# A change to a kernel

A Trainium2 kernel in raw Bass. Each change is traced through the code before it is run; then its result is given, and at the end why.

## The inputs

From the reference program:

~~~python
D_MODEL = 1024
BATCH = 1
SEQ = 128
DEPTH = 4
DEC_BATCH = 1
DEC_SEQ = 128
PAST_LEN = 128
GRID_W = 64
N_MIXERS = 3
N_DN = (DEPTH + 2) // 3
N_SC = (DEPTH + 1) // 3
N_NA = DEPTH // 3
N_DENSE = (DEPTH + 1) // 2
N_MOE = DEPTH // 2
DN_DK = 128
DN_DV = 128
DN_HEADS = D_MODEL // DN_DK
DN_CONV = 3
DN_CHUNK = 64
SC_CONV = 3
NA_HD = 64
NA_HEADS = D_MODEL // NA_HD
WIN_H = 8
WIN_W = 16
NA_QB = WIN_W
NA_KB = 2 * WIN_W
D_FF = 2816
N_EXPERTS = 8
TOP_K = 2
D_FF_EXPERT = 1408
EPS = 1e-6
NEG_INF = -1e30
kernel_name = "hybrid_diffusion_trunk_step"
~~~

## The kernel

This version passes the check below. Parts that the changes do not touch are left out, as marked.

~~~python
from contextlib import ExitStack
import numpy as np
import concourse.bass as bass
from concourse import mybir
ALU = mybir.AluOpType
ACT = mybir.ActivationFunctionType
AX = mybir.AxisListType
F32 = mybir.dt.float32
P = 128
DM = 1024
KC = DM // P
T = 128
# ... lines 13 to 17 left out
DFF, DFE, NE, TOP_K = 2816, 1408, 8, 2
# ... lines 19 to 22 left out
SLOTS = 11
SLOT = 3072
SCR = 3
LEV = 6
HB = 64
# ... lines 28 to 34 stand in the diff
C_CAP = C_RK + NE * NE
NCONST = C_CAP + 2 * P
def shape_constants():
    c = np.zeros((P, NCONST), np.float32)
# ... lines 39 to 79 left out
class Plan:
    def __init__(self):
        self.first, self.slot, self.before, self.arrived = [], [], [], []
        self.scratch, self.scratch_before, self.moe_slot, self.moe_before = {}, {}, {}, {}
        self.ada = {}
        holder, landed, ptr, held, k = [None] * SLOTS, [0] * SLOTS, 0, [], 0
        def add(n, dmas):
# ... lines 87 to 122 left out
PLAN = Plan()
DN_LAYERS = [l for l in range(DEPTH) if KIND[l] == "dn"]
def trunk(nc, a, outs):
    y_p, y_s, new_dn, new_k, new_v = outs
    with ExitStack() as ctx:
# ... lines 128 to 134 left out
        cst = sb("cst", [P, NCONST])
# ... lines 136 to 140 left out
        tick = sb("tick", [P, 1])
        work = sb("work", [P, 10240])
        wab = sb("wab", [P, KC, 32])
        rout = sb("rout", [P, KC, NE])
# ... lines 145 to 151 stand in the diff
        tri = [cst[:, C_TF:C_TF + P], cst[:, C_TB:C_TB + P]]
        blk64 = cst[:, C_BLK:C_BLK + P]
        identc = cst[:, C_IDC:C_IDC + HB]
        def level(l):
            v = cst[:, C_LEV + 2 * l * HB:C_LEV + (2 * l + 2) * HB].rearrange("p (d n) -> p d n", d=2)
            return v[:, :, None, :].to_broadcast([P, 2, 2, HB])
        def wk(off, *dims):
            n = int(np.prod(dims))
            assert off + n <= 10240
            v = work[:, off:off + n]
            if len(dims) == 1:
                return v
            names = "abcd"[:len(dims)]
            return v.rearrange("p (%s) -> p %s" % (" ".join(names), " ".join(names)),
                               **dict(zip(names, dims)))
# ... lines 167 to 176 left out
        W1, W2, W3, W4 = 2048, 4096, 6144, 8192
        xtok = wk(0, 2, DM)
        prow = wk(2048, 9, P)
        gate_s = wk(W1, 3, NT)
# ... lines 181 to 203 stand in the diff
        qT, kT, zT = wk(W1, KC, NT), wk(W2, KC, NT), wk(W3, KC, NT)
        vtok = wk(W4, H, 2, P)
        ktok = hT[:, 0:4, :].rearrange("p a b -> p (a b)").rearrange("p (h n) -> p h n", h=H)
        na_bias = wk(W3, NH, P)
# ... lines 208 to 215 left out
        kv_out, y_out = sem("kv_out"), sem("y_out")
        unit_done = sem("unit_done")
        p_pro, p_ss, p_gu, p_ab, p_at = (sem("p_" + n) for n in ("pro", "ss", "gu", "ab", "at"))
# ... lines 219 to 223 left out
        d_chain, d_pro, d_x, d_h, d_prod, d_act, d_mix, d_conv, d_l2, d_vt, d_kt, d_ct = (
# ... lines 225 to 227 left out
        d_dec, d_qd, d_m, d_r0, d_v = (sem("d_" + n) for n in ("dec", "qd", "m", "r0", "v"))
        d_loc, d_max, d_p, d_pt = (sem("d_" + n) for n in ("loc", "max", "p", "pt"))
        a_chain, a_pro, a_sq, a_rs, a_h, a_pj, a_sl, a_silu, a_l2sq, a_l2n, a_l2r, a_gate = (
            sem("a_" + n) for n in ("chain", "pro", "sq", "rs", "h", "pj", "sl", "silu", "l2sq", "l2n", "l2r", "gate"))
        a_dec, a_qe, a_ut, a_y, a_z, a_o = (sem("a_" + n) for n in ("dec", "qe", "ut", "y", "z", "o"))
        a_cp, a_exp, a_pt, a_mix = (sem("a_" + n) for n in ("cp", "exp", "pt", "mix"))
# ... lines 234 to 242 stand in the diff
        SL0 = {0: 0, 3: 12}
        L20 = {0: 0, 2: 12, 3: 20}
        VT0, KT0 = {0: 0, 2: 4, 3: 8}, {0: 0, 2: 2, 3: 4}
# ... lines 246 to 251 left out
        GATE, UP, GATE_D, UP_D = [0, 4, 6], [1, 5, 7], 2, 3
        PG, PU = [0, 2, 0], [1, 3, 1]
# ... lines 254 to 258 left out
        def spread(pairs, x, n):
            at = n * pairs + x
# ... lines 261 to 263 left out
        def sv(i, *dims):
            n = int(np.prod(dims))
            v = sm[:, i, 0:n]
            if len(dims) == 1:
                return v
            names = "abcd"[:len(dims)]
            return v.rearrange("p (%s) -> p %s" % (" ".join(names), " ".join(names)),
                               **dict(zip(names, dims)))
        DTB, EXPA, U_, BCP, MAX0, AU, EX, LN1, EB, G_, B1, BETA, GC, TG, EG, KD, NEG_EG, BKD = range(18)
        LG, CMB, MX4, GQ, SEL, MX = range(18, 24)
# ... lines 274 to 284 left out
        def ROWS512(l, core=False):
# ... lines 286 to 300 left out
        def _(sp):
# ... lines 302 to 304 left out
            done = [0]
# ... lines 306 to 324 left out
            def panel(n, w, n0, width):
                slot_free(n)
                dst = ring[:, PLAN.slot[n], 0:KC * width].rearrange("p (k n) -> p k n", k=KC)
# ... lines 328 to 341 left out
            for l in range(DEPTH):
# ... lines 343 to 381 left out
                if l % 2 == 0:
# ... lines 383 to 385 left out
                    with sp.Fori(1, DFF // DFE) as it:
                        for j in range(SLOTS):
                            sp.wait_ge(unit_done, it * SLOTS + (n0 + j - SLOTS + 1))
                            dense(it, j)
                else:
                    for j in range(SLOTS):
                        if PLAN.moe_before[l][j]:
# ... lines 393 to 399 stand in the diff
                            if j in GU_FREE:
                                sp.wait_ge(moe["p_gu"], (done[0] + r) * 6 + GU_FREE[j])
                            else:
                                sp.wait_ge(moe["p_dn"], (done[0] + r) * 4 + DN_FREE[j])
# ... lines 404 to 411 left out
        def _(po):
# ... lines 413 to 433 left out
            def dn_states(l):
# ... lines 435 to 440 left out
                for h in range(H):
                    po.wait_ge(a_o, H * i + h + 1)
                    po.dma_start(new_dn[0, j, :, h].rearrange("d k v -> k d v"), STG(l, h % 2)) \
# ... lines 444 to 468 stand in the diff
                po.dma_start(rpb_sb[3 * h:3 * h + 3, 48:79], a["na_rpb"][0, h, WIN_H - 2:WIN_H + 1, :]) \
                    .then_inc(rpb_in, 16)
            po.wait_ge(rpb_in, 16 * NH)
            po.dma_start(rpad.rearrange("r (c u) -> r c u", u=127),
                         rpb_sb[0:48, None, :].to_broadcast([48, GRID_W, 127])).then_inc(rpb_rows, 16)
# ... lines 474 to 502 left out
        def _(pe):
            def mm(out, lhsT, rhs, start=True, stop=True, **kw):
                return pe.matmul(out, lhsT, rhs, start=start, stop=stop, **kw)
# ... lines 506 to 537 left out
            def norm(s):
                for k in range(KC):
                    if k % 2 == 0:
# ... lines 541 to 546 stand in the diff
                for c in range(2):
                    for k in range(KC):
                        if s is not None and c == 0:
                            pe.wait_ge(d_h, 8 * s + k + 1)
                            pe.wait_ge(a_h, 8 * s + k + 1)
# ... lines 552 to 565 left out
            def deltanet(l):
# ... lines 567 to 645 left out
                    def f(h, p, hd, X, Y, Z):
                        pe.wait_ge(a_ut, nth(hd, lev - 1, LEV))
                        for c, r in blocks():
                            ins = mm(ps[r, X, HB * c:HB * c + HB], AT(l, p)[r, c, r], UT(l, p)[r, 0, c, :])
                        ins.then_inc(p_w, 1)
                    return f
                def s_ut(lev):
                    def f(h, p, hd, X, Y, Z):
                        pe.wait_ge(d_m, nth(hd, lev - 1, LEV - 1))
                        last = lev == LEV - 1
                        if not last:
                            for c, r in blocks():
                                mm(utps(Y, 0, c, r), UT(l, p)[r, 1, c, :], MW(l, p)[r, c, :], False, False,
                                   skip_group_check=True)
                        for c, r in blocks():
                            ins = mm(utps(Y, 1, c, r), MW(l, p)[r, c, :], UT(l, p)[r, 1, c, :], False, last,
                                     skip_group_check=True)
                        ins.then_inc(p_ut, 1)
# ... lines 664 to 711 left out
            def shortconv(l):
                u = PLAN.first[l]["in"]
                for n in range(12):
                    j, part = n // 3, n % 3
# ... lines 716 to 798 left out
                        scores(j + 1)
                    values(j)
                pe.wait_ge(a_mix, KC)
# ... lines 802 to 814 stand in the diff
                        g, k = m // 2, 4 * (m % 2) + c
                        ins = pe.transpose(ps[:, 4 + m, c * P:(c + 1) * P], hT[:, k, g * P:(g + 1) * P], ident)
# ... lines 817 to 834 stand in the diff
                    return ring[:, PLAN.moe_slot[l][j], 0:KC * width].rearrange("p (k n) -> p k n", k=KC)
                def down_rows(c):
                    j, at = (GATE_D + c, KC * DW) if c < 2 else (8 + (c - 2) // 3, (c - 2) % 3 * DM)
                    return ring[:, PLAN.moe_slot[l][j], at:at + DM]
                def landed(q, j):
                    pe.wait_ge(moe_in[j], q * (32 if j in (GATE_D, UP_D) else 16)
                               + (32 if j in (GATE_D, UP_D) else 16))
# ... lines 842 to 869 left out
                def down(q, s, first):
# ... lines 871 to 877 left out
                    for c in range(3 * s, min(3 * s + 3, 11)):
                        w = down_rows(c)
                        for b in range(STEPS):
                            x = P * (c % 3) + BLK * b if s < 3 else P * (c - 9) + CAP
                            lhsT = ma_T[:, s if s < 3 else b, x:x + BLK]
                            for g in range(4):
                                ins = mm(ps[BLK * g:BLK * (g + 1), 4 + b // 2, QUARTER * (b % 2):QUARTER * (b % 2 + 1)],
# ... lines 885 to 890 stand in the diff
                    turn(q, 0)
                    down(q, 0, first)
                    gate_up(q, 2, first)
                    turn(q, 1)
                    down(q, 1, first)
                    pe.wait_ge(moe["d_g"], q + (i + 2))
                    gather(0)
                    gather(1)
                    turn(q, 2)
                    down(q, 2, first)
                    down(q, 3, first)
                pe.wait_ge(moe["a_ht"], 2 * i + 2)
                pe.wait_ge(moe["d_ht"], 2 * i + 2)
                pe.wait_ge(moe["d_g"], q0 + (i + 1))
# ... lines 905 to 915 stand in the diff
                    pe.wait_ge(moe["d_yt"], 2 * i + g + 1)
                    for k in range(KC):
                        ins = pe.transpose(ps[:, 2 * g + k // 4, (k % 4) * P:(k % 4 + 1) * P],
                                           y_tok[:, g, k * P:(k + 1) * P], ident)
# ... lines 920 to 979 left out
        def _(act):
            chained = [0]
            def link(ins):
                chained[0] += 1
                ins.then_inc(a_chain, 1)
                act.wait_ge(a_chain, chained[0])
            def f(out, in_, fn, **kw):
                return act.activation(out, in_, fn, **kw)
# ... lines 988 to 1026 left out
            def deltanet(l):
# ... lines 1028 to 1063 left out
                def s_ut(lev):
                    def g(h, p, hd, X, Y):
                        act.wait_ge(p_ut, nth(hd, lev, LEV))
                        first = 256 if lev == LEV - 1 else 0
                        last = 256 if lev == 0 else 512
# ... lines 1069 to 1137 left out
            done = [0]
            def experts(l):
                i, q0 = l // 2, done[0]
                act.wait_ge(moe["d_lg"], i + 1)
                f(sv(CMB, 16), sv(CMB, 16), ACT.Exp).then_inc(moe["a_lg"], 1)
                for m in range(0, 4, 2):
                    act.wait_ge(moe["p_ht"], 4 * i + m + 1)
# ... lines 1145 to 1151 stand in the diff
                        act.wait_ge(moe["d_act"], q * 3 + s)
                    f(mg_s[0:CAP, DW:GW], ps[0:CAP, PG[s], DW:GW], ACT.Silu)
                    f(mg_s[:, 0:DW], ps[:, PG[s], 0:DW], ACT.Silu).then_inc(moe["a_silu"], 1)
                def turned(q, s, first):
                    act.wait_ge(moe["p_tr"], q * 3 + (s + 1))
                    if not first:
                        act.wait_ge(moe["p_dn"], q * 4)
                    f(ma_T[:, s, 0:2 * P + CAP], ps[:, 6, 0:2 * P + CAP], ACT.Copy).then_inc(moe["a_at"], 1)
# ... lines 1160 to 1171 stand in the diff
                    q = q0 + r
                    if not first:
                        output(q - 1)
                    gated(q, 0, first)
                    if not first:
                        store(q - 1, r - 1)
                    gated(q, 1, first)
                    turned(q, 0, first)
                    gated(q, 2, first)
# ... lines 1181 to 1200 stand in the diff
                    act.wait_ge(p_gu, it * SLOTS + (c0 + j + 1))
                    if not first or j >= 3:
                        act.wait_ge(d_act, it * SLOTS + (c0 + j - last_in(j) + 1))
                    f(gate_s[:, j % 3, :], ps[:, FB[j % 3], 0:NT], ACT.Silu).then_inc(a_silu, 1)
# ... lines 1205 to 1215 left out
        def _(dve):
            chained = [0]
            def link(ins):
                chained[0] += 1
                ins.then_inc(d_chain, 1)
                dve.wait_ge(d_chain, chained[0])
            tt, ts, stt, cp = dve.tensor_tensor, dve.tensor_scalar, dve.scalar_tensor_tensor, dve.tensor_copy
# ... lines 1223 to 1294 left out
            def deltanet(l):
# ... lines 1296 to 1348 left out
                def col(k, d, g, h):
                    n = (2 * d + g) * H + h
                    return sv(k, 32)[:, n:n + 1]
# ... lines 1352 to 1385 left out
                    def f(h, p, hd, X, Y, Z):
                        dve.wait_ge(p_w, nth(hd, lev - 1, LEV - 1))
                        tt(four(MW(l, p)), ps[:, X, 0:4 * HB].rearrange("p (d g n) -> p d g n", d=2, g=2), level(lev),
                           ALU.mult).then_inc(d_m, 1)
# ... lines 1390 to 1395 left out
                done = 0
                for h0 in range(0, H, 2):
                    for x, step in enumerate(steps):
                        for p in range(2):
                            step(h0 + p, p, H * i + h0 + p, 2 + 2 * p, 3 + 2 * p, 6 + p)
                        if l == 0:
# ... lines 1402 to 1407 left out
                            done = now
# ... lines 1409 to 1438 left out
            def attention(l):
# ... lines 1440 to 1463 left out
                def local(j):
# ... lines 1465 to 1471 left out
                    mx = sv(MX4, 32)[:, 8 * p:8 * p + 4]
# ... lines 1473 to 1486 left out
                for j in range(KC):
                    if j + 1 < KC:
                        local(j + 1)
                    weigh(j)
                    dve.wait_ge(p_pt, j + 1)
                    cp(PT(j % 2)[:, 1, :], ps[:, 5, 0:384]).then_inc(d_pt, 1)
# ... lines 1493 to 1499 stand in the diff
                other = lg[:, :, None, :].to_broadcast(shape)
                own = lg[:, :, :, None].to_broadcast(shape)
                tt(rk[:, 0], other, own, ALU.is_gt)
                link(tt(rk[:, 1], other, own, ALU.is_equal))
                lower = cst[:, C_RK:C_RK + 64].rearrange("p (e f) -> p e f", e=NE)
# ... lines 1505 to 1508 left out
                sel, mx = sv(SEL, 16), sv(MX, 4)
                dve.tensor_reduce(sel, rk[:, 0].rearrange("p g e f -> p (g e) f"), AX.X, ALU.add)
                link(dve.tensor_reduce(mx[:, 0:2], lg, AX.X, ALU.max))
                ts(sel, sel, float(TOP_K), None, ALU.is_lt).then_inc(moe["d_sel"], 1)
                dve.wait_ge(moe["d_sel"], i + 1)
                tt(e, lg, mx[:, 0:2, None].to_broadcast([P, 2, NE]), ALU.subtract).then_inc(moe["d_lg"], 1)
                dve.wait_ge(moe["a_lg"], i + 1)
# ... lines 1516 to 1578 stand in the diff
                dve.tensor_reduce(hi_lo[:, :, 0], col_v, AX.X, ALU.max)
                dve.tensor_reduce(hi_lo[:, :, 1], col_v, AX.X, ALU.add)
                link(dve.tensor_reduce(w_hi_lo[:, :, 1], col_w, AX.X, ALU.add))
# ... lines 1582 to 1586 left out
                ts(rows_at, hi_lo, -1.0, None, ALU.add).then_inc(moe["d_idx"], 1)
            def experts(l):
                i, q0 = l // 2, done[0]
# ... lines 1590 to 1608 stand in the diff
                    if not first:
                        dve.wait_ge(moe["p_tr"], q * 3 + (s - 2))
                    tt(ma_s[0:CAP, s, DW:GW], mg_s[0:CAP, DW:GW], ps[0:CAP, PU[s], DW:GW], ALU.mult)
                    tt(ma_s[:, s, 0:DW], mg_s[:, 0:DW], ps[:, PU[s], 0:DW], ALU.mult).then_inc(moe["d_act"], 1)
                def body(r, first):
                    q = q0 + r
                    if not first:
# ... lines 1616 to 1638 stand in the diff
                    for b in range(4):
                        dve.wait_ge(moe["p_yt"], 4 * i + 2 * g + b // 2 + 1)
                        for k in (2 * b, 2 * b + 1):
# ... lines 1642 to 1692 left out
~~~

## The check

Each version is built for the chip and then run in the instruction-level simulator with its race detector on. The run must end, and the outputs must be finite and agree with the reference within bounds. A version can fail by a data race, a semaphore race, a deadlock, NaN or inf, wrong values, a read of memory that it has not written, or a refusal by the build. The simulator fills memory that was never written with NaN and refuses most reads of bytes that still belong to an earlier tile.

## Change 1, to the kernel above

~~~diff
--- before.py
+++ after.py
@@ -28,7 +28,10 @@
 CAP, BLK, GW, DW = 96, 32, 384, 256
 STEPS, QUARTER = 3, 256
 EXTRA = 5
+NARROW = NE - 1
 COLS = NE + EXTRA + 1
+RND = NE + EXTRA
+CAND = 3 * NE
 KIND = ["dn", "sc", "na", "dn"]
 C_ID, C_ONE, C_TF, C_TB, C_BLK, C_NAM, C_IDC, C_LEV = 0, 128, 256, 384, 512, 640, 768, 832
 C_RK = C_LEV + LEV * 2 * HB
@@ -145,7 +148,7 @@
         arow = sb("arow", [P, 32])
         sm = sb("sm", [P, 24, 32])
         ps = ctx.enter_context(nc.psum_tensor("ps", [P, 8, 512], F32))
-        y_rows = nc.dram_tensor("y_rows", ((NE + EXTRA) * CAP, DM), F32, kind="Internal").ap()
+        y_rows = nc.dram_tensor("y_rows", (RND * P, DM), F32, kind="Internal").ap()
         rpad = nc.dram_tensor("rpb_rows", (NH * 3, GRID_W * 127), F32, kind="Internal").ap()
         ident = cst[:, C_ID:C_ID + P]
         ones = cst[:, C_ONE:C_ONE + P]
@@ -181,23 +184,26 @@
         act_s = wk(W1 + 768, 3, NT)
         rstd = wk(W1 + 1536, NT)
         h_tok = wk(0, 2, DM)
-        xg = wk(2048, KC, CAP)
-        ma_s, ma_T, mg_s = wk(2816, STEPS, GW), wk(3968, STEPS, GW), wk(5120, GW)
-        y_e = wk(5504, STEPS, QUARTER)
-        G_sel = wk(6272, 2, CAP)
-        y_hi, y_lo, y_tok = wk(0, 2, DM), wk(2048, 2, DM), wk(4096, 2, DM)
-        iota = wk(7680, P)
-        rk = wk(6464, 2, 2, NE * NE).rearrange("p a b (e f) -> p a b e f", e=NE)
-        slotv, combv, cand = wk(7808, 2, COLS), wk(7836, 2, COLS), wk(7864, 2, 2 * NE)
-        over = wk(7896, 2 * NE)
-        place, before_e = wk(7912, 2 * NE), wk(6720, 2, NE * NE).rearrange("p a (e f) -> p a e f", e=NE)
-        pick, picked = wk(7928, EXTRA, 2 * NE), wk(6848, 2, EXTRA * 2 * NE)
-        col_v, col_w = wk(8008, 2, COLS), wk(8036, 2, COLS)
-        hi_lo, w_hi_lo = wk(8064, 2, 2), wk(8068, 2, 2)
-        experts_f = wk(8072, COLS)
-        rows_at = wk(8086, 2, 2).bitcast(mybir.dt.uint32)
-        order_e = wk(8090, COLS).bitcast(mybir.dt.int32)
-        rounds = wk(8132, 1).bitcast(mybir.dt.int32)
+        xg = wk(2048, KC, P)
+        ma_s, ma_T, mg_s = wk(3072, STEPS, GW), wk(4480, STEPS, GW), wk(5888, GW)
+        ma_sd, ma_Td = wk(4224, DW), wk(5632, DW)
+        y_e, y_w = wk(6272, STEPS, QUARTER), wk(6272, DM)
+        G_sel = wk(7296, 2, P)
+        y_lo, y_hi, y_tok = wk(7552, 2, DM), wk(0, 2, DM), wk(2048, 2, DM)
+        pick, picked = wk(7552, RND, CAND), wk(7864, 2, RND * CAND)
+        rk = wk(8488, 2, 2, NE * NE).rearrange("p a b (e f) -> p a b e f", e=NE)
+        before_e = wk(8744, 2, NE * NE).rearrange("p a (e f) -> p a e f", e=NE)
+        raw, cand, where, taken = wk(8872, 2, NE), wk(8888, 2, CAND), wk(8936, CAND), wk(8960, CAND)
+        count, top_e, cap_e, is_top = wk(8984, NE), wk(8992, 1), wk(8993, NE), wk(9001, NE)
+        comb_c = wk(9009, 2, CAND)
+        iota = wk(9600, P)
+        slotv, combv = wk(9728, 2, COLS), wk(9756, 2, COLS)
+        col_v, col_w = wk(9784, 2, COLS), wk(9812, 2, COLS)
+        hi_lo, w_hi_lo = wk(9840, 2, 2), wk(9844, 2, 2)
+        experts_f, cap_r = wk(9848, COLS), wk(9862, COLS)
+        rows_at = wk(9876, 2, 2).bitcast(mybir.dt.uint32)
+        order_e = wk(9880, COLS).bitcast(mybir.dt.int32)
+        rounds = wk(9894, 1).bitcast(mybir.dt.int32)
         sc_b, sc_c = wk(W1, 2, 2, NT), wk(W1 + 1024, 2, 2, NT)
         sc_cu = wk(W2, 2, 2, 2, 130)
         sc_y = wk(W3, 2, 2, NT)
@@ -234,9 +240,10 @@
         o_z, filled = sem("o_z"), sem("filled")
         moe_in = [sem(f"moe_in{x}") for x in range(SLOTS)]
         moe = {n: sem(f"m_{n}") for n in
-             ("p_gu", "p_tr", "p_dn", "p_ga", "p_ht", "p_rt", "p_yt",
-              "a_silu", "a_at", "a_y", "a_xg", "a_ht", "a_lg", "a_hi",
-              "d_act", "d_y", "d_g", "d_xg", "d_ht", "d_sel", "d_np", "d_lg", "d_idx", "d_yt", "y_out", "o_all", "y_in0", "y_in1")}
+             ("p_gu", "p_tr", "p_dn", "p_ga", "p_ht", "p_rt", "p_yt", "p_gd", "p_td",
+              "a_silu", "a_at", "a_y", "a_xg", "a_ht", "a_lg", "a_lo", "a_sd", "a_td",
+              "d_act", "d_y", "d_g", "d_xg", "d_ht", "d_sel", "d_np", "d_lg", "d_idx", "d_yt", "d_ad", "y_out", "o_all", "o_but",
+              "lo_in", "hi_in0", "hi_in1")}
         ctx.enter_context(nc.allow_non_contiguous_dma("weight panels and small parameters"))
         PE_STEPS, AT_STEP = 16, [0, 1, 3, 5, 7, 9, 11, 14]
         PJ0 = {0: 0, 1: 16, 2: 24, 3: 36}
@@ -393,7 +400,8 @@
                             free(*PLAN.moe_before[l][j])
                         expert(0, j)
                     sp.wait_ge(moe["d_np"], l // 2 + 1)
-                    n_more = sp.value_load(rounds[0:1, 0:1], min_val=NE - 1, max_val=NE - 1 + EXTRA)
+                    n_last = sp.value_load(rounds[0:1, 0:1], min_val=1, max_val=1 + EXTRA)
+                    n_more = sp.snap(n_last + (NARROW - 1))
                     with sp.Fori(0, n_more) as r:
                         e = sp.value_load(order_e[0:1, bass.ds(r + 1, 1)], min_val=0, max_val=NE - 1)
                         for j in (0, 1, 4, 5, 2, 3, 6, 7, 8, 9, 10):
@@ -444,25 +452,30 @@
                         .then_inc(state_out[h % 2], 16)
             dn_small(0)
             po.memset(tick[0:1, :], 0.0).then_inc(moe["y_out"], 64)
-            for x in range(4):
-                po.dma_start(y_rows[NE * CAP + 120 * x:NE * CAP + 120 * (x + 1), :], a["x_prompt"][0, 0:120, :]) \
-                    .then_inc(filled, 16)
+            for x in range(RND):
+                r0 = CAP if x < NARROW else 0
+                po.dma_start(y_rows[P * x + r0:P * (x + 1), :], a["x_prompt"][0, r0:P]).then_inc(filled, 16)
             done = [0]
             def experts(l):
                 i, q0 = l // 2, done[0]
                 po.wait_ge(moe["d_np"], i + 1)
-                n_more = po.value_load(rounds[0:1, 0:1], min_val=NE - 1, max_val=NE - 1 + EXTRA)
-                done[0] = po.snap(q0 + n_more + 1)
+                n_last = po.value_load(rounds[0:1, 0:1], min_val=1, max_val=1 + EXTRA)
+                done[0] = po.snap(q0 + n_last + NARROW)
+                def fetch(dst, x, landed):
+                    for g in range(2):
+                        po.indirect_dma_start(dst[:, g, :], None, y_rows,
+                                              bass.IndirectOffsetOnAxis(ap=rows_at[:, g, x:x + 1], axis=0)) \
+                            .then_inc(landed[g], 16)
+                po.wait_ge(moe["y_out"], done[0] * 64)
+                po.tensor_tensor(tick[0:1, :], iota[0:1, 0:1], iota[0:1, 0:1], ALU.mult).then_inc(moe["o_but"], 1)
+                po.wait_ge(moe["d_idx"], i + 1)
+                po.wait_ge(moe["o_but"], i + 1)
+                po.wait_ge(filled, 16 * RND)
+                fetch(y_lo, 1, [moe["lo_in"]] * 2)
                 po.wait_ge(moe["y_out"], done[0] * 64 + 64)
                 po.tensor_tensor(tick[0:1, :], iota[0:1, 0:1], iota[0:1, 0:1], ALU.mult).then_inc(moe["o_all"], 1)
-                po.wait_ge(moe["d_idx"], i + 1)
                 po.wait_ge(moe["o_all"], i + 1)
-                po.wait_ge(filled, 64)
-                for g in range(2):
-                    for dst, x in ((y_hi, 0), (y_lo, 1)):
-                        po.indirect_dma_start(dst[:, g, :], None, y_rows,
-                                              bass.IndirectOffsetOnAxis(ap=rows_at[:, g, x:x + 1], axis=0)) \
-                            .then_inc(moe[f"y_in{g}"], 16)
+                fetch(y_hi, 0, [moe["hi_in0"], moe["hi_in1"]])
             po.memset(rpb_sb[0:48, :], 0.0).then_inc(o_z, 1)
             po.wait_ge(o_z, 1)
             for h in range(NH):
@@ -541,6 +554,8 @@
                         pe.wait_ge(a_sq, 4 * s + k // 2 + 1)
                     ins = mm(ps[:, 7, 0:NT], ones, hT[:, k, :], k == 0, k == KC - 1)
                 ins.then_inc(p_ss, 1)
+                for _ in range(6):
+                    mm(ps[:, 6, 0:2 * P], ident, cst[:, C_TF:C_TF + 2 * P])
             def project(n, b, rhs, s=None):
                 arrive(n)
                 w = ring[:, PLAN.slot[n], 0:KC * 256].rearrange("p (k n) -> p k n", k=KC)
@@ -802,13 +817,14 @@
             done = [0]
             def experts(l):
                 s, i, q0 = 2 * l + 1, l // 2, done[0]
-                pe.wait_ge(d_h, 8 * s + 8)
-                pe.wait_ge(a_h, 8 * s + 8)
+                mm(ps[:, 1, 0:P], ones, tri[0])
                 pe.wait_ge(small_in, SMALL[l] + (16 if l == 3 else 0))
-                for g in range(2):
-                    for k in range(KC):
+                for k in range(KC):
+                    pe.wait_ge(d_h, 8 * s + k + 1)
+                    pe.wait_ge(a_h, 8 * s + k + 1)
+                    for g in range(2):
                         ins = mm(ps[:, 2, 8 * g:8 * g + 8], hT[:, k, g * P:(g + 1) * P], rout[:, k, :],
-                                 k == 0, k == KC - 1)
+                                 k == 0 and g == 0, k == KC - 1, skip_group_check=True)
                 ins.then_inc(moe["p_rt"], 1)
                 for m in range(4):
                     for c in range(4):
@@ -817,18 +833,15 @@
                     ins.then_inc(moe["p_ht"], 1)
                 pe.wait_ge(moe["d_sel"], i + 1)
                 sel = sv(SEL, 2, NE)
-                mm(ps[:, 3, 0:8], tri[0], sel[:, 0, :])
-                mm(ps[:, 3, 8:16], tri[0], sel[:, 1, :], True, False)
-                mm(ps[:, 3, 8:16], ones, sel[:, 0, :], False, True)
-                mm(ps[:, 3, 16:24], ones, sel[:, 0, :], True, False)
-                mm(ps[:, 3, 16:24], ones, sel[:, 1, :], False, True)
-                mm(ps[:, 3, P:2 * P], ones, tri[0]).then_inc(moe["p_rt"], 1)
-                pe.wait_ge(moe["d_np"], i + 1)
+                mm(ps[:, 3, 0:16], tri[0], sv(SEL, 16), True, False, skip_group_check=True)
+                mm(ps[:, 3, 8:16], ones, sel[:, 0, :], False, True, skip_group_check=True).then_inc(moe["p_rt"], 1)
+                mm(ps[:, 0, 0:8], ones, sel[:, 0, :], True, False)
+                mm(ps[:, 0, 0:8], ones, sel[:, 1, :], False, True).then_inc(moe["p_rt"], 1)
                 def gather(half):
                     for c in range(4):
                         k = 4 * half + c
                         for g in range(2):
-                            ins = mm(ps[:, 7 - 5 * half, c * CAP:(c + 1) * CAP], h_tok[:, g, k * P:(k + 1) * P],
+                            ins = mm(ps[:, 7 - 5 * half, c * P:(c + 1) * P], h_tok[:, g, k * P:(k + 1) * P],
                                      G_sel[:, g, :], g == 0, g == 1)
                     ins.then_inc(moe["p_ga"], 1)
                 def weights(j, width):
@@ -885,6 +898,68 @@
                                          lhsT, w[:, QUARTER * g:QUARTER * (g + 1)], c == 0 and b % 2 == 0, c == 10,
                                          skip_group_check=True)
                     ins.then_inc(moe["p_dn"], 1)
+                def whole(q, j, bank, at, width):
+                    landed(q, j)
+                    w = weights(j, width)
+                    for k in range(KC):
+                        ins = mm(ps[:, bank, at:at + width], xg[:, k, :], w[:, k, :], k == 0, k == KC - 1)
+                    return ins
+                def gate_up_wide(q, s):
+                    if s == 0:
+                        pe.wait_ge(moe["a_xg"], q + (i + 1))
+                        pe.wait_ge(moe["d_xg"], q + (i + 1))
+                    if s == 2:
+                        pe.wait_ge(moe["d_act"], q * 3 + 1)
+                    whole(q, GATE[s], PG[s], 0, GW).then_inc(moe["p_gu"], 1)
+                    whole(q, UP[s], PU[s], 0, GW).then_inc(moe["p_gu"], 1)
+                def turn_wide(q, s):
+                    pe.wait_ge(moe["d_act"], q * 3 + (s + 1))
+                    if s > 0:
+                        pe.wait_ge(moe["a_at"], q * 3 + s)
+                    if s == 2:
+                        pe.wait_ge(moe["a_td"], q - (7 * i + 6))
+                    for c in range(3):
+                        ins = pe.transpose(ps[:, 6, c * P:(c + 1) * P], ma_s[:, s, c * P:(c + 1) * P], ident)
+                    ins.then_inc(moe["p_tr"], 1)
+                def turn_last(q):
+                    pe.wait_ge(moe["d_ad"], q - (7 * i + 6))
+                    pe.wait_ge(moe["a_at"], q * 3 + 2)
+                    for c in range(2):
+                        ins = pe.transpose(ps[:, 6, c * P:(c + 1) * P], ma_sd[:, c * P:(c + 1) * P], ident)
+                    ins.then_inc(moe["p_td"], 1)
+                def down_wide(q, s):
+                    if s < 3:
+                        pe.wait_ge(moe["a_at"], q * 3 + (s + 1))
+                    else:
+                        pe.wait_ge(moe["a_td"], q - (7 * i + 6))
+                    if s == 0:
+                        pe.wait_ge(moe["a_y"], q)
+                        pe.wait_ge(moe["d_y"], q)
+                    for j in {0: (8,), 1: (9,), 2: (10,), 3: ()}[s]:
+                        landed(q, j)
+                    for c in range(3 * s, min(3 * s + 3, 11)):
+                        w = down_rows(c)
+                        lhsT = ma_T[:, s, P * (c % 3):P * (c % 3 + 1)] if s < 3 else ma_Td[:, P * (c - 9):P * (c - 8)]
+                        for x in range(2):
+                            ins = mm(ps[:, 4 + x, :], lhsT, w[:, 512 * x:512 * x + 512], c == 0, c == 10)
+                    ins.then_inc(moe["p_dn"], 1)
+                def wide(q):
+                    gate_up_wide(q, 0)
+                    gate_up_wide(q, 1)
+                    turn_wide(q, 0)
+                    down_wide(q, 0)
+                    whole(q, GATE_D, 7, 0, DW)
+                    whole(q, UP_D, 7, DW, DW).then_inc(moe["p_gd"], 1)
+                    gate_up_wide(q, 2)
+                    turn_wide(q, 1)
+                    down_wide(q, 1)
+                    turn_last(q)
+                    pe.wait_ge(moe["d_g"], q + (i + 2))
+                    gather(0)
+                    gather(1)
+                    turn_wide(q, 2)
+                    down_wide(q, 2)
+                    down_wide(q, 3)
                 def body(q, first):
                     gate_up(q, 0, first)
                     gate_up(q, 1, first)
@@ -905,11 +980,13 @@
                 gather(0)
                 gather(1)
                 body(q0, True)
+                with pe.Fori(1, NARROW) as r:
+                    body(q0 + r, False)
                 pe.wait_ge(moe["d_np"], i + 1)
-                n_more = pe.value_load(rounds[0:1, 0:1], min_val=NE - 1, max_val=NE - 1 + EXTRA)
-                with pe.Fori(0, n_more) as r:
-                    body(q0 + 1 + r, False)
-                done[0] = pe.snap(q0 + n_more + 1)
+                n_last = pe.value_load(rounds[0:1, 0:1], min_val=1, max_val=1 + EXTRA)
+                with pe.Fori(0, n_last) as r:
+                    wide(q0 + NARROW + r)
+                done[0] = pe.snap(q0 + n_last + NARROW)
                 pe.wait_ge(moe["a_xg"], done[0] + (i + 1))
                 pe.wait_ge(moe["d_xg"], done[0] + (i + 1))
                 for g in range(2):
@@ -1145,7 +1222,7 @@
                     f(h_tok[:, m // 2, 0:512], ps[:, 4 + m, :], ACT.Copy).then_inc(moe["a_ht"], 1)
                 def tokens(q):
                     act.wait_ge(moe["p_ga"], q * 2 + (2 * i + 1))
-                    f(xg[:, 0:4, :].rearrange("p k n -> p (k n)"), ps[:, 7, 0:4 * CAP], ACT.Copy).then_inc(moe["a_xg"], 1)
+                    f(xg[:, 0:4, :].rearrange("p k n -> p (k n)"), ps[:, 7, :], ACT.Copy).then_inc(moe["a_xg"], 1)
                 def gated(q, s, first):
                     act.wait_ge(moe["p_gu"], q * 6 + (2 * s + 1))
                     if not first or s > 0:
@@ -1160,12 +1237,12 @@
                 def output(q):
                     act.wait_ge(moe["p_dn"], q * 4 + 4)
                     act.wait_ge(moe["y_out"], q * 64 + 64)
-                    f(y_e[:, 0:2, :].rearrange("p b n -> p (b n)"), ps[:, 4, :], ACT.Copy).then_inc(moe["a_y"], 1)
+                    f(y_w[:, 0:512], ps[:, 4, :], ACT.Copy).then_inc(moe["a_y"], 1)
                 def store(q, r):
                     act.wait_ge(moe["a_y"], q + 1)
                     act.wait_ge(moe["d_y"], q + 1)
                     for x in range(4):
-                        act.dma_start(y_rows[bass.ds(r * CAP, CAP), QUARTER * x:QUARTER * (x + 1)]
+                        act.dma_start(y_rows[bass.ds(r * P, CAP), QUARTER * x:QUARTER * (x + 1)]
                                       .rearrange("(b t) n -> t b n", b=STEPS), y_e[BLK * x:BLK * (x + 1)]) \
                             .then_inc(moe["y_out"], 16)
                 def body(r, first):
@@ -1181,20 +1258,57 @@
                     turned(q, 1, first)
                     tokens(q + 1)
                     turned(q, 2, first)
+                def store_wide(q, r):
+                    act.wait_ge(moe["a_y"], q + 1)
+                    act.wait_ge(moe["d_y"], q + 1)
+                    for x in range(4):
+                        act.dma_start(y_rows[bass.ds(r * P + BLK * x, BLK), :], y_w[BLK * x:BLK * (x + 1), :]) \
+                            .then_inc(moe["y_out"], 16)
+                def gated_wide(q, s):
+                    act.wait_ge(moe["p_gu"], q * 6 + (2 * s + 1))
+                    if s == 2:
+                        act.wait_ge(moe["d_ad"], q - (7 * i + 6))
+                    else:
+                        act.wait_ge(moe["d_act"], q * 3 + s)
+                    f(mg_s, ps[:, PG[s], 0:GW], ACT.Silu).then_inc(moe["a_silu"], 1)
+                def turned_wide(q, s):
+                    act.wait_ge(moe["p_tr"], q * 3 + (s + 1))
+                    act.wait_ge(moe["p_dn"], q * 4)
+                    f(ma_T[:, s, :], ps[:, 6, 0:GW], ACT.Copy).then_inc(moe["a_at"], 1)
+                def wide(r):
+                    q = q0 + r
+                    gated_wide(q, 0)
+                    gated_wide(q, 1)
+                    turned_wide(q, 0)
+                    act.wait_ge(moe["p_gd"], q - (7 * i + 6))
+                    act.wait_ge(moe["d_act"], q * 3 + 2)
+                    f(mg_s[:, 0:DW], ps[:, 7, 0:DW], ACT.Silu).then_inc(moe["a_sd"], 1)
+                    gated_wide(q, 2)
+                    turned_wide(q, 1)
+                    act.wait_ge(moe["p_td"], q - (7 * i + 6))
+                    act.wait_ge(moe["p_dn"], q * 4)
+                    f(ma_Td, ps[:, 6, 0:DW], ACT.Copy).then_inc(moe["a_td"], 1)
+                    tokens(q + 1)
+                    turned_wide(q, 2)
+                    output(q)
+                    store_wide(q, r)
                 tokens(q0)
                 body(0, True)
+                with act.Fori(1, NARROW) as r:
+                    body(r, False)
+                output(q0 + NARROW - 1)
+                store(q0 + NARROW - 1, NARROW - 1)
+                act.wait_ge(filled, 16 * RND)
                 act.wait_ge(moe["d_np"], i + 1)
-                n_more = act.value_load(rounds[0:1, 0:1], min_val=NE - 1, max_val=NE - 1 + EXTRA)
-                with act.Fori(0, n_more) as r:
-                    body(r + 1, False)
-                last = act.snap(q0 + n_more)
-                done[0] = act.snap(last + 1)
-                output(last)
-                store(last, n_more)
+                n_last = act.value_load(rounds[0:1, 0:1], min_val=1, max_val=1 + EXTRA)
+                with act.Fori(0, n_last) as r:
+                    wide(r + NARROW)
+                done[0] = act.snap(q0 + n_last + NARROW)
                 act.wait_ge(moe["d_idx"], i + 1)
+                act.wait_ge(moe["lo_in"], 32 * (i + 1))
                 for g in range(2):
-                    act.wait_ge(moe[f"y_in{g}"], 32 * (i + 1))
-                    f(y_hi[:, g, :], y_hi[:, g, :], ACT.Copy, scale=w_hi_lo[:, g, 0:1]).then_inc(moe["a_hi"], 1)
+                    ins = f(y_lo[:, g, :], y_lo[:, g, :], ACT.Copy, scale=w_hi_lo[:, g, 1:2])
+                ins.then_inc(moe["a_lo"], 1)
             def ffn(l):
                 c0 = FFN0[l]
                 def unit(it, j, first):
@@ -1493,7 +1607,7 @@
             done = [0]
             def routing(l):
                 i = l // 2
-                dve.wait_ge(moe["p_rt"], 2 * i + 1)
+                dve.wait_ge(moe["p_rt"], 3 * i + 1)
                 lg, e = sv(LG, 2, NE), sv(CMB, 2, NE)
                 link(cp(sv(LG, 16), ps[:, 2, 0:16]))
                 shape = [P, 2, NE, NE]
@@ -1516,63 +1630,81 @@
                 link(tt(sv(CMB, 16), sv(CMB, 16), sel, ALU.mult))
                 link(dve.tensor_reduce(mx[:, 2:4], e, AX.X, ALU.add))
                 link(dve.reciprocal(mx[:, 2:4], mx[:, 2:4]))
-                dve.memset(slotv[:, :, NE:COLS], -1.0)
-                link(dve.memset(combv[:, :, NE:COLS], 0.0))
-                tt(combv[:, :, 0:NE], e, mx[:, 2:4, None].to_broadcast([P, 2, NE]), ALU.mult)
-                dve.wait_ge(moe["p_rt"], 2 * i + 2)
-                link(tt(slotv[:, :, 0:NE], ps[:, 3, 0:16].rearrange("p (g e) -> p g e", g=2),
-                        sv(SEL, 2, NE), ALU.mult))
-                link(ts(slotv[:, :, 0:NE], slotv[:, :, 0:NE], -1.0, None, ALU.add))
-                link(ts(iota, ps[:, 3, P:2 * P], -1.0, None, ALU.add))
+                ts(iota, ps[:, 1, 0:P], -1.0, None, ALU.add)
+                dve.memset(slotv[:, :, RND:COLS], -1.0)
+                dve.memset(combv[:, :, RND:COLS], 0.0)
+                for x in range(3):
+                    ins = tt(comb_c[:, :, NE * x:NE * (x + 1)], e, mx[:, 2:4, None].to_broadcast([P, 2, NE]), ALU.mult)
+                dve.wait_ge(moe["p_rt"], 3 * i + 2)
+                link(tt(raw, ps[:, 3, 0:16].rearrange("p (g e) -> p g e", g=2), sv(SEL, 2, NE), ALU.mult))
+                link(ts(raw, raw, -1.0, None, ALU.add))
+                for g in range(2):
+                    ins = ts(G_sel[:, g, :], iota, raw[:, g, 0:1], None, ALU.is_equal)
+                ins.then_inc(moe["d_g"], 1)
                 for m in range(1, 4, 2):
                     dve.wait_ge(moe["p_ht"], 4 * i + m + 1)
                     cp(h_tok[:, m // 2, 512:1024], ps[:, 4 + m, :]).then_inc(moe["d_ht"], 1)
             def overflow(l):
                 i = l // 2
-                both = [P, 2, NE]
+                es = iota[:, 0:NE]
+                link(stt(taken[:, 0:NE], count, float(NE), es, ALU.mult, ALU.subtract))
+                link(dve.tensor_reduce(top_e, taken[:, 1:NE], AX.X, ALU.max))
+                link(ts(is_top, taken[:, 0:NE], top_e, None, ALU.is_equal))
+                link(dve.memset(is_top[:, 0:1], 0.0))
+                link(tt(cap_e, is_top, es, ALU.mult))
+                link(dve.tensor_reduce(top_e, cap_e, AX.X, ALU.add))
+                link(ts(cap_e, es, top_e, None, ALU.is_gt))
+                link(tt(where[:, 0:NE], es, cap_e, ALU.subtract))
+                link(ts(cap_e, where[:, 0:NE], -1.0, float(NARROW), ALU.mult, ALU.add))
+                link(tt(cap_e, cap_e, is_top, ALU.mult))
+                link(tt(where[:, 0:NE], where[:, 0:NE], cap_e, ALU.add))
+                link(ts(cap_e, is_top, float(P - CAP), float(CAP), ALU.mult, ALU.add))
+                link(tt(count, count, cap_e, ALU.subtract))
+                dve.memset(taken[:, 0:NE], 1.0)
                 for x in range(2):
-                    ts(over[:, NE * x:NE * (x + 1)], ps[:, 3, 16:24], float(CAP * (x + 1)) + 0.5, None, ALU.is_gt)
-                    ins = ts(cand[:, :, NE * x:NE * (x + 1)], slotv[:, :, 0:NE], float(1 - CAP * (x + 1)), None, ALU.add)
-                link(ins)
+                    ts(taken[:, NE * (x + 1):NE * (x + 2)], count, float(P * x) + 0.5, None, ALU.is_gt)
+                ts(cand[:, :, 0:NE], raw, 1.0, None, ALU.add)
+                link(tt(cand[:, :, NE:2 * NE], raw, cap_e[:, None, :].to_broadcast([P, 2, NE]), ALU.subtract))
+                ts(cand[:, :, 2 * NE:CAND], cand[:, :, NE:2 * NE], float(1 - P), None, ALU.add)
+                link(ts(cand[:, :, NE:2 * NE], cand[:, :, NE:2 * NE], 1.0, None, ALU.add))
                 lower = cst[:, C_RK:C_RK + 64].rearrange("p (e f) -> p e f", e=NE)
                 for x in range(2):
-                    ins = tt(before_e[:, x], over[:, None, NE * x:NE * (x + 1)].to_broadcast([P, NE, NE]), lower, ALU.mult)
+                    ins = tt(before_e[:, x], taken[:, None, NE * (x + 1):NE * (x + 2)].to_broadcast([P, NE, NE]), lower,
+                             ALU.mult)
                 link(ins)
                 mx = sv(MX, 4)
-                dve.tensor_reduce(place, before_e.rearrange("p a e f -> p (a e) f"), AX.X, ALU.add)
-                dve.tensor_reduce(mx[:, 0:1], over[:, 0:NE], AX.X, ALU.add)
-                link(dve.tensor_reduce(mx[:, 1:2], over, AX.X, ALU.add))
-                link(ts(place[:, NE:2 * NE], place[:, NE:2 * NE], mx[:, 0:1], None, ALU.add))
-                shape = [P, EXTRA, 2 * NE]
-                link(tt(pick, place[:, None, :].to_broadcast(shape), iota[:, 0:EXTRA, None].to_broadcast(shape),
+                dve.tensor_reduce(where[:, NE:CAND], before_e.rearrange("p a e f -> p (a e) f"), AX.X, ALU.add)
+                dve.tensor_reduce(mx[:, 0:1], taken[:, NE:2 * NE], AX.X, ALU.add)
+                link(dve.tensor_reduce(mx[:, 1:2], taken[:, NE:CAND], AX.X, ALU.add))
+                link(ts(where[:, 2 * NE:CAND], where[:, 2 * NE:CAND], mx[:, 0:1], None, ALU.add))
+                link(ts(where[:, NE:CAND], where[:, NE:CAND], float(NE), None, ALU.add))
+                shape = [P, RND, CAND]
+                link(tt(pick, where[:, None, :].to_broadcast(shape), iota[:, 0:RND, None].to_broadcast(shape),
                         ALU.is_equal))
-                link(tt(pick, pick, over[:, None, :].to_broadcast(shape), ALU.mult))
-                four = [P, EXTRA, 2, NE]
-                by_e = pick.rearrange("p x (a e) -> p x a e", a=2)
-                part = picked.rearrange("p g (x c) -> p g x c", x=EXTRA)
+                link(tt(pick, pick, taken[:, None, :].to_broadcast(shape), ALU.mult))
+                part = picked.rearrange("p g (x c) -> p g x c", x=RND)
+                of_e = [P, RND, 3, NE]
+                link(tt(part[:, 0].rearrange("p x (a e) -> p x a e", a=3), pick.rearrange("p x (a e) -> p x a e", a=3),
+                        iota[:, None, None, 0:NE].to_broadcast(of_e), ALU.mult))
+                link(dve.tensor_reduce(experts_f[:, 0:RND], part[:, 0], AX.X, ALU.add))
+                cp(order_e[:, 0:RND], experts_f[:, 0:RND])
+                ts(rounds, mx[:, 1:2], 1.0, None, ALU.add).then_inc(moe["d_np"], 1)
                 for g in range(2):
                     ins = tt(part[:, g], pick, cand[:, g, None, :].to_broadcast(shape), ALU.mult)
                 link(ins)
-                dve.tensor_reduce(slotv[:, :, NE:NE + EXTRA], part, AX.X, ALU.add).then_inc(d_chain, 1)
-                chained[0] += 1
-                dve.wait_ge(d_chain, chained[0])
-                link(ts(slotv[:, :, NE:NE + EXTRA], slotv[:, :, NE:NE + EXTRA], -1.0, None, ALU.add))
+                link(dve.tensor_reduce(slotv[:, :, 0:RND], part, AX.X, ALU.add))
+                link(ts(slotv[:, :, 0:RND], slotv[:, :, 0:RND], -1.0, None, ALU.add))
                 for g in range(2):
-                    ins = tt(part[:, g].rearrange("p x (a e) -> p x a e", a=2), by_e,
-                             combv[:, g, None, None, 0:NE].to_broadcast(four), ALU.mult)
+                    ins = tt(part[:, g], pick, comb_c[:, g, None, :].to_broadcast(shape), ALU.mult)
                 link(ins)
-                link(dve.tensor_reduce(combv[:, :, NE:NE + EXTRA], part, AX.X, ALU.add))
-                cp(experts_f[:, 0:NE], iota[:, 0:NE])
-                link(tt(part[:, 0].rearrange("p x (a e) -> p x a e", a=2), by_e,
-                        iota[:, None, None, 0:NE].to_broadcast(four), ALU.mult))
-                link(dve.tensor_reduce(experts_f[:, NE:NE + EXTRA], part[:, 0], AX.X, ALU.add))
-                cp(order_e[:, 0:NE + EXTRA], experts_f[:, 0:NE + EXTRA])
-                ts(rounds, mx[:, 1:2], float(NE - 1), None, ALU.add).then_inc(moe["d_np"], 1)
+                link(dve.tensor_reduce(combv[:, :, 0:RND], part, AX.X, ALU.add))
             def chosen_rows(l):
-                ts(col_v, slotv, -0.5, None, ALU.is_gt)
-                link(ts(col_w, slotv, float(CAP) - 0.5, None, ALU.is_lt))
+                ts(cap_r, iota[:, 0:COLS], float(NARROW), float(P - CAP), ALU.is_ge, ALU.mult)
+                link(ts(col_v, slotv, -0.5, None, ALU.is_gt))
+                link(ts(cap_r, cap_r, float(CAP), None, ALU.add))
+                link(tt(col_w, slotv, cap_r[:, None, :].to_broadcast([P, 2, COLS]), ALU.is_lt))
                 link(tt(col_w, col_w, col_v, ALU.mult))
-                link(ts(experts_f, iota[:, 0:COLS], float(CAP), 1.0, ALU.mult, ALU.add))
+                link(ts(experts_f, iota[:, 0:COLS], float(P), 1.0, ALU.mult, ALU.add))
                 link(tt(col_v, slotv, experts_f[:, None, :].to_broadcast([P, 2, COLS]), ALU.add))
                 link(tt(col_v, col_v, col_w, ALU.mult))
                 link(tt(col_w, col_w, combv, ALU.mult))
@@ -1590,19 +1722,37 @@
                 routing(l)
                 def col(t, g, q):
                     return t[:, g, q:q + 1] if isinstance(q, int) else t[:, g, bass.ds(q, 1)]
-                def chosen(q, r, first):
-                    if not first:
-                        dve.wait_ge(moe["p_ga"], q * 2 + 2 * i)
+                def chosen(q, r):
+                    dve.wait_ge(moe["p_ga"], q * 2 + 2 * i)
                     for g in range(2):
-                        ins = ts(G_sel[:, g, :], iota[:, 0:CAP], col(slotv, g, r), None, ALU.is_equal)
+                        ins = ts(G_sel[:, g, :], iota, col(slotv, g, r), None, ALU.is_equal)
                     ins.then_inc(moe["d_g"], 1)
                 def tokens(q):
                     dve.wait_ge(moe["p_ga"], q * 2 + (2 * i + 2))
-                    cp(xg[:, 4:8, :].rearrange("p k n -> p (k n)"), ps[:, 2, 0:4 * CAP]).then_inc(moe["d_xg"], 1)
+                    cp(xg[:, 4:8, :].rearrange("p k n -> p (k n)"), ps[:, 2, :]).then_inc(moe["d_xg"], 1)
                 def output(q):
                     dve.wait_ge(moe["p_dn"], q * 4 + 4)
                     dve.wait_ge(moe["y_out"], q * 64 + 64)
                     cp(y_e[:, 2, :], ps[:, 5, 0:QUARTER]).then_inc(moe["d_y"], 1)
+                def output_wide(q):
+                    dve.wait_ge(moe["p_dn"], q * 4 + 4)
+                    dve.wait_ge(moe["y_out"], q * 64 + 64)
+                    cp(y_w[:, 512:1024], ps[:, 5, :]).then_inc(moe["d_y"], 1)
+                def gated_wide(q, s):
+                    dve.wait_ge(moe["a_silu"], q * 3 + (s + 1))
+                    dve.wait_ge(moe["p_gu"], q * 6 + (2 * s + 2))
+                    dve.wait_ge(moe["p_tr"], q * 3 + (s - 2))
+                    tt(ma_s[:, s, :], mg_s, ps[:, PU[s], 0:GW], ALU.mult).then_inc(moe["d_act"], 1)
+                def wide(r):
+                    q = q0 + r
+                    gated_wide(q, 0)
+                    gated_wide(q, 1)
+                    dve.wait_ge(moe["a_sd"], q - (7 * i + 6))
+                    tt(ma_sd, mg_s[:, 0:DW], ps[:, 7, DW:2 * DW], ALU.mult).then_inc(moe["d_ad"], 1)
+                    chosen(q + 1, r + 1)
+                    gated_wide(q, 2)
+                    tokens(q + 1)
+                    output_wide(q)
                 def gated(q, s, first):
                     dve.wait_ge(moe["a_silu"], q * 3 + (s + 1))
                     dve.wait_ge(moe["p_gu"], q * 6 + (2 * s + 2))
@@ -1616,23 +1766,26 @@
                         output(q - 1)
                     gated(q, 0, first)
                     gated(q, 1, first)
-                    chosen(q + 1, r + 1, False)
+                    chosen(q + 1, r + 1)
                     gated(q, 2, first)
                     tokens(q + 1)
-                chosen(q0, 0, True)
+                dve.wait_ge(moe["p_rt"], 3 * i + 3)
+                link(cp(count, ps[:, 0, 0:NE]))
+                tokens(q0)
                 overflow(l)
-                tokens(q0)
                 chosen_rows(l)
-                n_more = dve.value_load(rounds[0:1, 0:1], min_val=NE - 1, max_val=NE - 1 + EXTRA)
                 body(0, True)
-                with dve.Fori(0, n_more) as r:
-                    body(r + 1, False)
-                last = dve.snap(q0 + n_more)
-                done[0] = dve.snap(last + 1)
-                output(last)
+                with dve.Fori(1, NARROW) as r:
+                    body(r, False)
+                output(q0 + NARROW - 1)
+                n_last = dve.value_load(rounds[0:1, 0:1], min_val=1, max_val=1 + EXTRA)
+                with dve.Fori(0, n_last) as r:
+                    wide(r + NARROW)
+                done[0] = dve.snap(q0 + n_last + NARROW)
+                dve.wait_ge(moe["a_lo"], i + 1)
                 for g in range(2):
-                    dve.wait_ge(moe["a_hi"], 2 * i + g + 1)
-                    stt(y_tok[:, g, :], y_lo[:, g, :], w_hi_lo[:, g, 1:2], y_hi[:, g, :], ALU.mult, ALU.add) \
+                    dve.wait_ge(moe[f"hi_in{g}"], 16 * (i + 1))
+                    stt(y_tok[:, g, :], y_hi[:, g, :], w_hi_lo[:, g, 0:1], y_lo[:, g, :], ALU.mult, ALU.add) \
                         .then_inc(moe["d_yt"], 1)
                 for g in range(2):
                     t = slice(g * P, (g + 1) * P)
~~~

### Trace

**1. The hunks in order.**
- Constants: NARROW=7, RND=13, CAND=24; `y_rows` becomes 13*128 rows.
- `work` views are relaid out; `y_w`, `ma_sd`, `ma_Td` are new and `xg` and `G_sel` widen to 128.
- Semaphores `p_gd`, `p_td`, `a_sd`, `a_td`, `d_ad`, `a_lo`, `o_but`, `lo_in`, `hi_in0/1`.
- SP runs `n_last + 6` rounds after round 0.
- Pool fills 13 blocks and splits the fetch into low and high.
- PE: six extra matmuls into bank 6 per norm; routing uses banks 1, 2, 3, 0; `wide` rounds use banks 0 to 7.
- ACT and DVE get matching wide rounds; the overflow tables have 24 candidates; final scaling starts with `y_lo`.

**2. Space in `work`.** `xg` 2048..3072, `ma_s` ..4224, `ma_sd` ..4480, `ma_T` ..5632, `ma_Td` ..5888, `mg_s` ..6272, `y_w` ..7296, `G_sel` ..7552. `pick` takes 312, to 7864; `picked` 624, to 8488; `comb_c` ends at 9057. `y_lo` ends at 9600, where `iota` starts, and `rounds` ends at 9895, under 10240. `y_lo` covers only routing temporaries, and Pool waits for `d_idx` before fetching. No live overlap there.

**3. Round counts.** SP does 1 + (n_last+6). PE does 1 + 6 + n_last, as do ACT and DVE. With n_last=6 that is 13. `order_e[r+1]` reaches 12 of 14, and `chosen(q+1, r+1)` reaches column 13 of 14, memset to -1. The snaps agree: q0+n_last+7.

**4. Routing.** `p_rt` now rises three times, with waits 3i+1, 3i+2, 3i+3. `mm(ps[:, 1, 0:P], ones, tri[0])` precedes the first increment, so `iota` reads finished data. In bank 2 only k=0, g=0 starts; g=1 lands on clear bits and overwrites, as the Trainium skill's PSUM page allows for disjoint columns. Bank 3 does the same: the 16-wide start, then an add on columns 8:16. Bank 0 holds the counts; `cp(count, ...)` is linked before `tokens(q0)`, which raises `d_xg`. The wait at the head of narrow `gate_up` is left out.

**5. Order of experts.** `is_top[:,0]` is cleared, so expert 0 stays in round 0, matching `expert(0, j)` and the early `raw[:, g, 0:1]`. For top=3: experts 0,1,2 keep their places, 4..7 become 3..6, and expert 3 becomes 3+(7-3)=7. `cand` thirds are raw+1, raw-cap+1 and raw-cap-127, so after the final -1 each is a zero-based slot. The values hold.

**6. Wide semaphore numbers.** Layer i=0, first wide q=7: q-(7i+6)=1. Layer i=1 with n0 earlier wide rounds: q=14+n0, giving 1+n0. Each wide round gives six `p_gu`, three `p_tr`, four `p_dn`, three `a_at`, and one each of `p_gd`, `a_sd`, `d_ad`, `p_td`, `a_td`. Counts agree.

**7. Is there a cycle inside `wide`?** PE reaches `p_gd` after `down_wide(0)`, which needs ACT's `turned_wide(0)`, placed before the `p_gd` wait. ACT `gated_wide(2)` needs `d_ad`, which needs `a_sd`, already issued. `turn_last` needs `d_ad` and `a_at` 3q+2; ACT supplies the latter after PE's `turn_wide(1)`. No cycle.

**8. Banks in `wide`.** Bank 7: `turn_last` waits `d_ad` before `gather(0)` overwrites it. Bank 6: `turn_wide(2)` waits `a_td`, and the next round's `turn_wide(0)` follows `down_wide(2)`, which waited `a_at` 3q+3. Bank 2: `gather(1)` waits for `d_g`, raised after `gated_wide(1)`. Banks 4 and 5 wait `a_y` and `d_y` at q. These close.

**9. Do the weights arrive before each wide read?** `down_rows(c)` gives, for c<2, `j, at = (GATE_D + c, KC * DW)`. So c=0 reads slot j=2 and c=1 slot j=3, at elements 2048..3072. c=2 reads j=8.

`down_wide(q, 0)` waits for arrivals only through `{0: (8,), ...}[s]`. What did PE wait for before it in `wide(q)`? `gate_up_wide(q,0)` lands j=0 and 1; `gate_up_wide(q,1)` lands 4 and 5; `turn_wide` lands none. `whole(q, GATE_D, ...)` and `whole(q, UP_D, ...)`, the calls that wait on `moe_in[2]` and `moe_in[3]`, come after `down_wide(q, 0)`.

For q=7, the first wide round, the needed value is 7*32+32=256 on both semaphores. PE reads both slots' down rows before testing either. Narrow rounds leave at most 224 proven, for the previous expert's load.

**10. Does anything else order these loads?** SP issues `(0, 1, 4, 5, 2, 3, 6, 7, 8, ...)`, so 2 and 3 are issued before 8. PE's wait on `moe_in[8]` proves only slot 8's load. The Trainium skill's DMA page says that completion is not FIFO per issuing engine and that only the full count shows that all data has landed. SP's visible waits before refills are on `p_gu` and `p_dn`, consumption counts rather than arrivals of 2 or 3. ACT and DVE wait on no `moe_in` in the printed wide code. The accesses are unordered, and this round always runs, since n_last is at least 1.

**11. The early low fetch.** Pool waits `y_out >= done*64`, so the last `store_wide` may be in flight while `fetch(y_lo, 1, ...)` reads `y_rows`. Are the touched rows disjoint? Low is the smaller row of two, so its round is earlier than the last; true addresses do not meet. The source operand names all of `y_rows`, however, and whether a detector uses indices or the whole tensor is not shown. This remains only possible. The high fetch waits for all stores. No increment of the last store can fill the earlier count, since `output(q)` waits q*64+64 before that store is issued.

**12. Remaining places.** `y_hi` overlays `h_tok`: the last dummy gather precedes the final `p_dn`, so it closes. `y_tok` overlays `xg` and `ma_s`: DVE waits `hi_in`, behind `store_wide`, behind `a_y`; closed. Wide stores over filled rows wait for `filled`. The norm's bank 6 matmuls follow all square waits; left-out lines hold some earlier bank 6 readers.

**13. Weighing.** The strongest fault is PE's read of ring slots 2 and 3 in `down_wide(q, 0)` ahead of their arrival waits, unordered in the first wide round of layer 1. The whole-tensor low fetch is a second, weaker race later in that layer. A stale read could also give wrong values, but a detector should report the conflict first. The forecast is a data race on the expert weight ring.

Verdict before the run: it fails with a data race (chance of passing: 17 in 100).

### Result

The version passed the check. It also gave the right result on a Trainium2 chip.

## Why change 1 passed

A near version failed with a data race:

~~~text
PsumBankConflict: PSUM bank conflict (core 0): Activation READ(ps) and the earlier PE WRITE(ps) both use PSUM bank 6, partitions 0-31, and nothing orders them: the earlier instruction is PE instruction #2898 and engine Activation is only synchronized with PE instructions through #2890.
Prior Instruction I-4497 :  PE Matmult out=[dt.float32@ps_set+3088:[[4096, 128], [1, 8]]] in=[dt.float32@sm_set+712:[[768, 128], [1, 8]], dt.float32@cst_set+128:[[1920, 128], [1, 128]]] start_tensor_calc=False stop_tensor_calc=True tile_size=(128, 128) tile_position=(0, 0)  update:S[m_p_rt]++1
[cut]
~~~

From that version to this one (the hunks that bear on the fault; 7 others are left out):

~~~diff
--- before.py
+++ after.py
@@ -835,6 +836,6 @@
                 mm(ps[:, 3, 0:16], tri[0], sv(SEL, 16), True, False, skip_group_check=True)
                 mm(ps[:, 3, 8:16], ones, sel[:, 0, :], False, True, skip_group_check=True).then_inc(moe["p_rt"], 1)
-                mm(ps[:, 6, 16:24], ones, sel[:, 0, :], True, False)
-                mm(ps[:, 6, 16:24], ones, sel[:, 1, :], False, True).then_inc(moe["p_rt"], 1)
+                mm(ps[:, 0, 0:8], ones, sel[:, 0, :], True, False)
+                mm(ps[:, 0, 0:8], ones, sel[:, 1, :], False, True).then_inc(moe["p_rt"], 1)
                 def gather(half):
                     for c in range(4):
@@ -1647,6 +1647,4 @@
             def overflow(l):
                 i = l // 2
-                dve.wait_ge(moe["p_rt"], 3 * i + 3)
-                link(cp(count, ps[:, 6, 16:24]))
                 es = iota[:, 0:NE]
                 link(stt(taken[:, 0:NE], count, float(NE), es, ALU.mult, ALU.subtract))
@@ -1774,17 +1770,17 @@
                     gated(q, 2, first)
                     tokens(q + 1)
+                dve.wait_ge(moe["p_rt"], 3 * i + 3)
+                link(cp(count, ps[:, 0, 0:NE]))
+                tokens(q0)
                 overflow(l)
-                tokens(q0)
                 chosen_rows(l)
                 body(0, True)
                 with dve.Fori(1, NARROW) as r:
                     body(r, False)
-                wide(NARROW, True)
+                output(q0 + NARROW - 1)
                 n_last = dve.value_load(rounds[0:1, 0:1], min_val=1, max_val=1 + EXTRA)
-                with dve.Fori(1, n_last) as r:
-                    wide(r + NARROW, False)
-                last = dve.snap(q0 + n_last + (NARROW - 1))
-                done[0] = dve.snap(last + 1)
-                output_wide(last)
+                with dve.Fori(0, n_last) as r:
+                    wide(r + NARROW)
+                done[0] = dve.snap(q0 + n_last + NARROW)
                 dve.wait_ge(moe["a_lo"], i + 1)
                 for g in range(2):
~~~

The easiest place to break is the token count `mm(ps[:, 0, 0:8], ...)`. It follows the four groups of transposes into `ps[:, 4 + m, :]`, and ACT copies banks 4 and 6 to `h_tok` after `p_ht` only.

The near version put the count in `ps[:, 6, 16:24]`. The message's offset 3088 is 6*512+16, its `sm_set+712` is `sel[:, 1, :]`, and the update is `m_p_rt`. Counting back from #2898 gives two count matmuls, two in bank 3 and four transposes for m=3. #2890 is therefore the last m=2 transpose, so the ACT read is very likely the m=2 copy. Nothing made PE wait for it, and the Trainium skill's PSUM page forbids two engines in one bank and quadrant at once.

Bank 0 has no such reader. DVE copies `ps[:, 0, 0:NE]` after `p_rt` 3i+3 and before `tokens(q0)` raises `d_xg`; the narrow PE wait that would use it is left out.

The ring read in `down_wide(q, 0)` also holds, likely through `landed(q, 8)`. SP issues slots 2 and 3 before 8. The DMA page says an increment lands only after every earlier write of that SDMA engine. If slot 8's load uses all 16 engines, its full count covers both. Its shape is left out.

The trace in hindsight. Step 10 went wrong: "PE's wait on `moe_in[8]` proves only slot 8's load". It took "not FIFO per issuing engine" as a bar on any inference between DMAs. The page's counterexample is a later k = 1 DMA after a k = 16 one. The same passage makes each increment strongly ordered behind its engine's earlier writes.

The printed order `(0, 1, 4, 5, 2, 3, 6, 7, 8, 9, 10)` and the 128-partition ring pointed to a later load spread over all 16 engines. Step 10 should have asked for k. Step 9's numbers, 256 and 224, are right, but its missing direct wait is not a missing order. Step 13 inherits the error.

Step 11's second race is not reported in the passing version, which has that early fetch; its disjoint-row argument stands.

Step 4 handled the bank 0 count but never set bank choice against the `h_tok` copies from banks 4 to 7, where the near version failed. The printed `ps[:, 4 + m, :]` shows it.

To carry over. When a small matmul result moves to another PSUM bank, list which engines may still be reading that bank, whatever the columns. Before calling a DMA arrival unproven, check whether a later waited DMA from the same issuing engine used every SDMA engine that the earlier one did.
